# A change to a kernel

A Trainium2 kernel in raw Bass. Each change is traced through the code before it is run; then its result is given, and at the end why.

## The inputs

From the reference program:

~~~python
D_MODEL = 2048
BATCH = 1
SEQ = 256
DEPTH = 2
MIX_WIDTH = D_MODEL
A_HEAD_DIM = 64
A_WIDTH = 3 * D_MODEL // 8
A_Q_HEADS = A_WIDTH // A_HEAD_DIM
A_KV_HEADS = A_Q_HEADS // 3
A_GROUP = A_Q_HEADS // A_KV_HEADS
A_KV_WIDTH = A_KV_HEADS * A_HEAD_DIM
WINDOW = 128
ATTN_BLOCK = 128
ROPE_THETA = 500000.0
ROT_DIM = A_HEAD_DIM // 4
B_WIDTH = D_MODEL // 4
B_CONV_WIDTH = 31
C_HEAD_DIM = 128
C_HEADS = (MIX_WIDTH - A_WIDTH - B_WIDTH) // C_HEAD_DIM
C_WIDTH = C_HEADS * C_HEAD_DIM
C_CONV_WIDTH = 4
CHUNK = 64
EPS = 1e-6
MAX_POS_OFFSET = 4096
COL_SPLITS = (A_WIDTH, A_KV_WIDTH, A_KV_WIDTH, A_WIDTH,
              2 * B_WIDTH, B_WIDTH,
              3 * C_WIDTH, C_HEADS, C_HEADS, C_WIDTH)
IN_COLS = sum(COL_SPLITS)
EXPAND = 2
D_INNER = EXPAND * D_MODEL
PLE_DIM = 256
N_MIXERS = 2
POOL_WINDOWS = (2, 4, 8, 16)
N_POOL_GROUPS = len(POOL_WINDOWS)
POOL_GROUP_DIM = D_INNER // N_POOL_GROUPS
LRU_HEADS = 16
LRU_BLOCK = D_INNER // LRU_HEADS
CONV_WIDTH = 4
def setup_inputs(seed=0):
    out = dict(first_inputs(seed))
    for name, value in second_inputs(seed + 1).items():
        if name != "x":
            out[name + "_2"] = value
    return out
def setup_inputs(seed=0):
    import zlib
    import numpy as np
    out = dict(_drawn_inputs(seed))
    spreads = {}
    factors = {'norm_w': 2.894,
     'q_norm_w': 8.0,
     'k_norm_w': 8.0,
     'sinks': 18.051,
     'b_conv_b': 5.075,
     'b_ln_w': 8.0,
     'b_ln_b': 8.0,
     'b_pw_b': 6.482,
     'c_onorm_w': 5.056,
     'conv_b_2': 26.952,
     'lru_ba_2': 194.001,
     'lru_bx_2': 64.0,
     'g_ple_in_2': 32.84,
     'g_pre_2': 6.934,
     'g_post_2': 8.0,
     'pool_b_2': 8.0,
     'pool_scale_2': 8.0,
     'lru_wa_2': 4.732,
     'g_ple_out_2': 8.0}
    for name, (base, spread) in spreads.items():
        noise = np.random.default_rng([zlib.crc32(name.encode()), seed]).standard_normal(out[name].shape)
        drawn = base * np.exp(spread * noise) if base else spread * noise
        out[name] = __import__('jax').numpy.asarray(drawn.astype(out[name].dtype))
    for name, factor in factors.items():
        out[name] = (out[name] * factor).astype(out[name].dtype)
    return out
~~~

## The kernel

This version passes the check below. Parts that the changes do not touch are left out, as marked.

~~~python
import numpy as np
import concourse.bass as bass
from concourse import mybir
from contextlib import ExitStack
F32 = mybir.dt.float32
F32R = mybir.dt.float32r
I32 = mybir.dt.int32
ALU = mybir.AluOpType
ACT = mybir.ActivationFunctionType
AX = mybir.AxisListType
# ... lines 11 to 17 stand in the diff
NP = len(PIECES)
LNEXP = "natural_log_exp_and_others"
SEMS = ("warm", "head", "near", "tab", "pos", "xt0", "xt1", "xt2", "xt3", "xt4", "xt5", "xt6", "xt7", "xt8", "xt9", "w0", "w1", "w2", "w3", "w4", "saved", "back", "gpost0", "gpost1", "gpost2", "gpost3", "gple", "pT", "out",
        "chunk", "half", "norm_p", "dn_p", "cf_p", "at_p",
        "hi", "ev_a", "norm_a", "dn_a", "cf_a", "at_a", "y_a", "u_a", "step_a", "post_a",
        "lo", "ev_v", "norm_v", "dn_v", "cf_v", "at_v", "y_v", "x_v", "uc_v", "d_v", "z_v", "step_v", "post_v")
def piece(i):
    return range(sum(PIECES[:i]), sum(PIECES[:i + 1]))
def plan():
# ... lines 27 to 30 left out
    for i in range(NP):
        ch.append(("w_in", 0, piece(i)[0], PIECES[i], 2048, 512))
# ... lines 33 to 107 left out
    up = lambda m: ((i[:, None] // m) == (i[None, :] // m)) & ((i[:, None] % m) < m // 2) & ((i[None, :] % m) >= m // 2)
# ... lines 109 to 142 left out
class Signals:
    def __init__(self, nc, ctx):
        self.sem = {n: ctx.enter_context(nc.semaphore("s_" + n)) for n in SEMS}
        self.count = {}
        self.at = {}
        self.bank = {}
        self.final = False
    def up(self, name, *key, by=1):
        self.count[name] = self.count.get(name, 0) + by
        if not self.final:
            assert not key or (name, key) not in self.at, (name, key)
            self.at[name, key] = self.count[name]
        return self.sem[name], by
    def to(self, name, *key):
        return self.sem[name], self.at[name, key] if self.final else 1
# ... lines 158 to 168 left out
    def wait_ge(self, sem, value):
        if self.seen.get(id(sem), 0) < value:
            self.seen[id(sem)] = value
            self.e.wait_ge(sem, value)
def rest(n):
    for _ in range(n):
        yield
def sides_of():
# ... lines 177 to 183 left out
    def finish(g):
        while g in active:
            move(g)
    def begin(g, first=False):
        active.insert(0 if first else len(active), g)
        return g
    return begin, pump, finish
def program(nc, wall, tab, pos_d, pT_d, xin, xT_d, gpost_d, gplo_d, xsave, out):
    chunks = plan()
    NCH = len(chunks)
    AT, NT = column_table()
    split_at = [c for c in range(NCH) if chunks[c][0] in SPLIT]
    split_no = {c: s for s, c in enumerate(split_at)}
# ... lines 197 to 202 stand in the diff
        W = ctx.enter_context(nc.sbuf_tensor("W", [128, NRAW, SLOT], F32))
        WL = nc.alloc_sbuf_tensor_at("WL", [128, NRAW, SLOT], F32R, offset=nc.sbuf_base - 4 * NRAW * SLOT)
# ... lines 205 to 212 stand in the diff
            return nc.alloc_sbuf_tensor_at(name, shape, dt, offset=q_at + 4 * off)
        X = over("X", 10240, [128, 2, 2048])
        Y = over("Y", 0, [128, 16, 256])
        X0 = over("X0", 0, [128, 16, 256])
        SQ0 = over("SQ0", 4096, [128, 16, 256])
# ... lines 218 to 224 left out
        PS = ctx.enter_context(nc.psum_tensor("PS", [128, 4096], F32))
        K = Signals(nc, ctx)
        up, to = K.up, K.to
# ... lines 228 to 245 left out
        def bank(g, b):
            if g in POOL_G or g in LRU_G:
                return PS[:, 2048 * (g % 2) + 512 * b:2048 * (g % 2) + 512 * b + 512]
            if g in LAST_G:
                return PS[:, 1024 * (g % 4) + 512 * b:1024 * (g % 4) + 512 * b + 512]
            return PS[:, 1024 * (g % 2) + 512 * b:1024 * (g % 2) + 512 * b + 512]
# ... lines 252 to 257 left out
        ident, ones = tbl("ident"), tbl("ones")
# ... lines 259 to 273 left out
        HB = sc(16950, 1144).rearrange("p (m c) -> p m c", m=4)
        CFT = sc(16950, 1024)
# ... lines 276 to 279 left out
        ACC = QA[:, 2560:3584].rearrange("p (m c) -> p m c", m=4)
# ... lines 281 to 284 left out
        PTH = nc.alloc_sbuf_tensor_at("PTH", [128, 2, 256], F32R, offset=q_at - 4 * 512)
        ZT = Q[:, 8192:10240].rearrange("p (i c) -> p i c", i=8)
        PU, PA, PB = (Q[:, 18432 + 1088 * k:19520 + 1088 * k].rearrange("p (i c) -> p i c", i=4) for k in range(3))
        RAWL = Q[:, 14336:15372].rearrange("p (i c) -> p i c", i=4)
        UCS = (Q[:, 15372:16396], Q[:, 20512:21536])
# ... lines 290 to 295 stand in the diff
        ng = SM[:, 672:704]
        LEVELS = (4, 8, 16, 32, 64, 128)
        def rb(n):
            return RBT[:, :].unsqueeze(1).to_broadcast([128, n, 256])
        def hl_of(n, kt):
            return ("norm_v", n, "hl", kt | 1 if n in (1, 2) and kt < 12 else kt)
# ... lines 302 to 308 left out
        for c, ch in enumerate(chunks):
            count[ch[0], ch[1]] = c
        za_end = {}
        for c, (name, l, k0, nk, c0, n) in enumerate(chunks):
# ... lines 313 to 321 left out
        for c, (name, l, k0, nk, c0, n) in enumerate(chunks):
# ... lines 323 to 329 left out
        def sync(e, w):
            K_slot = [0]
            off = 0
            for c, (name, l, k0, nk, c0, n) in enumerate(chunks):
# ... lines 334 to 338 left out
                if c >= NRAW:
                    w.wait_ge(*to("chunk", c - NRAW))
                m = nk * n
                e.dma_start(W[:, c % NRAW, 0:m], wall[off:off + 128 * m].rearrange("(p f) -> p f", p=128)).then_inc(
# ... lines 343 to 349 left out
            for g in range(4):
                w.wait_ge(*to("x_v", "end", 1, g))
# ... lines 352 to 354 left out
        def tensor(e, w):
            begin, pump, finish = sides_of()
            here = {"c": 0, "g": 0, "s": 0}
            freed = [None] * 4
            def mm(o, l, r, start=True, stop=True):
                return e.matmul(o, l, r, start=start, stop=stop, skip_group_check=True)
            def side(key, *free):
                i = here["s"] % 4
                here["s"] += 1
                for f in freed[i] or ():
                    w.wait_ge(*to(*f))
                freed[i] = free
                K.bank[key] = i
                return PS[:, 2048 + 512 * i:2560 + 512 * i]
# ... lines 369 to 380 left out
            class Group:
                def __init__(self, src, ready, ncols, mode, nk):
# ... lines 383 to 385 left out
                    self.bank = [bank(self.g, b) for b in range(4 if mode == "wide" else 2)]
                def feed(self, kts=None, col=0, half=None, hi_first=False):
                    c = here["c"]
                    name, l, k0, nk, c0, n = chunks[c]
                    if c in split_no:
                        s = split_no[c] % NSPL
                        hi, lo = (v[:, i, 0:nk * n].rearrange("p (k n) -> p k n", k=nk)
                                  for v, i in ((WH, s), (WL, c % NRAW)))
                        if not hi_first:
                            w.wait_ge(*to("lo", c))
                    else:
                        raw = W[:, c % NRAW, 0:nk * n].rearrange("p (k n) -> p k n", k=nk)
                        w.wait_ge(*to(f"w{c % NRAW}", c))
                    if self.done == 0:
                        released(self.g)
                    kts = range(k0, k0 + nk) if kts is None else kts
                    for kl, kt in enumerate(kts):
                        for r in () if hi_first else self.ready(kt):
                            w.wait_ge(*to(*r))
                        x = self.src(kt)
                        x = x if isinstance(x, tuple) else (x[:, 0], x[:, 1], x) if c in split_no else x
                        if c not in split_no:
                            passes = ((raw, x),)
                        elif self.mode == "wide":
                            passes = ((lo, x[0]), (hi, x[2].rearrange("p k t -> p (k t)")))
                        else:
                            passes = ((lo, x[0]), (hi, x[1]), (hi, x[0]))
                        if hi_first:
                            passes = ((hi, x[0]), (lo, x[0]), (hi, x[1]))
                            w.wait_ge(*to("norm_a", 0, "hh", kt))
                        for n_p, (wt, s) in enumerate(passes):
# ... lines 417 to 421 left out
                            end = kl == nk - 1 and n_p == len(passes) - 1
# ... lines 423 to 435 left out
                            if end and half is None:
                                i.then_inc(*up("chunk", c))
                            elif end:
                                i.then_inc(*up("half", *half))
# ... lines 440 to 444 left out
                def halves(self, l):
                    c = here["c"]
                    name, _, k0, nk, c0, n = chunks[c]
                    hi, lo = (v[:, i, 0:nk * n].rearrange("p (k n) -> p k n", k=nk)
                              for v, i in ((WH, split_no[c] % NSPL), (WL, c % NRAW)))
                    w.wait_ge(*to("lo", c))
                    for j in range(2):
# ... lines 452 to 456 left out
                        i.then_inc(*(up("chunk", c) if j else up("half", "t0", l)))
# ... lines 458 to 470 left out
            def turn(n, i, *ready):
                both = [side(("norm", n, k), ("norm_a", n, "xt", k + 1) if n in (1, 2) and i < 3 else
                             ("norm_v", n, "hl", k + 1)) for k in (4 * i, 4 * i + 2)]
                if n < 3 or i:
                    w.wait_ge(*to(*ready))
                for t in range(2):
                    if n >= 3 and i == 0:
                        w.wait_ge(*(to(*ready) if t else to("x_v", "first", ready[1], ready[2])))
                    for k, b in zip((4 * i, 4 * i + 2), both):
# ... lines 480 to 482 left out
                        if t:
                            o.then_inc(*up("norm_p", n, k))
            def first_opening():
# ... lines 486 to 498 stand in the diff
                w.wait_ge(*to("norm_a", 0, "rb"))
                b = side(("norm", 0, "sm"), ("norm_v", 0, "sm"))
                for t in range(2):
                    o = e.transpose(b[:, 128 * t:128 * t + 128], RBT[:, 128 * t:128 * t + 128], ident)
                o.then_inc(*up("norm_p", 0, "sm"))
            def opening(n, *steps, mode="cm"):
                def factors():
                    yield from rest(13 if n == 4 else 11)
                    b = side(("norm", n, "rb"), ("norm_v", n, "rb"))
                    w.wait_ge(*to("norm_v", n, "diag"))
                    mm(b[:, 0:256], ones, SM[:, 704:960]).then_inc(*up("norm_p", n, "rb"))
                    yield
                g = Group(from_h, lambda kt: [hl_of(n, kt)], 512, mode, 16)
                if mode != "tm":
                    begin(factors())
# ... lines 514 to 517 left out
            def decays(l):
# ... lines 519 to 522 left out
                mm(b[:, 16:28], ones, gs[:, 12:24], start=False).then_inc(*up("dn_p", l, "gc"))
# ... lines 524 to 530 left out
            def delta_net(l):
                yield from rest(21 + 8)
                sq = sc(0, 3072)
                w.wait_ge(*to("dn_a", l, "sq"))
                for k in range(6):
                    b = side(("dn", l, "ss", k), ("dn_a", l, "ln", k))
                    mm(b, ones, sq[:, 512 * k:512 * k + 512]).then_inc(*up("dn_p", l, "ss", k))
# ... lines 538 to 556 left out
                lo, hi = slice(0, 64), slice(64, 128)
# ... lines 558 to 663 left out
                for k in range(2):
# ... lines 665 to 668 left out
                    i.then_inc(*up("dn_p", l, "wk", k))
# ... lines 670 to 695 left out
                for k in range(2):
                    b = side(("dn", l, "o", 1, k), ("dn_a", l, "o", 1, k))
                    for h in range(3 * k, 3 * k + 3):
                        o = b[:, 128 * (h % 3):128 * (h % 3) + 128]
                        hs = slice(128 * h, 128 * h + 128)
                        mm(o, SS[:, hs], CQ[:, of(1, h)], start=(h % 3 == 0), stop=False)
                        i = mm(o, VN[:, hs], DI[:, of(1, h)], start=False)
# ... lines 703 to 705 left out
                for k in range(3):
                    b = side(("dn", l, "on", k), ("dn_a", l, "on", k))
                    mm(b, ones, DI[:, 512 * k:512 * k + 512]).then_inc(*up("dn_p", l, "on", k))
# ... lines 709 to 723 stand in the diff
                q4 = QK.rearrange("p (t n d) -> p t n d", t=2, n=16)
                kr = KR.rearrange("p (t n r d) -> p t n r d", t=2, n=4, r=2)
                qt = QT.rearrange("p (i t) -> p i t", i=6)
# ... lines 727 to 729 left out
                for k in range(5):
                    b = side(("at", l, "qt", k), ("at_a", l, "qt", k))
# ... lines 732 to 862 left out
                    if g < 3:
                        load_u(g + 1)
                out_part(0, 3, halves=2)
# ... lines 866 to 885 stand in the diff
                            i.then_inc(*up("chunk", c))
                    here["c"] += 1
                    for _ in range(4):
                        pump()
                assert here["g"] + 1 == LRU_G[0]
                for i in range(2):
                    turn(4, i, "x_v", "end", 0, i)
                opening(4, *((i, "x_v", "end", 0, i) for i in (2, 3)))
# ... lines 894 to 926 left out
        def scalar(e, w):
            begin, pump, finish = sides_of()
            here = {"c": 0, "g": 0}
            past = []
            def act(o, a, f, *sig, lag=0, **k):
                if len(past) > lag:
                    w.wait_ge(*past[-1 - lag])
                sig = sig or ("step_a",)
                e.activation(o, a, f, **k).then_inc(*up(*sig))
                past.append((K.sem[sig[0]], K.count[sig[0]]))
            def lnexp():
                e.preload_act_table_set(LNEXP)
            def high(c):
# ... lines 940 to 942 left out
                w.wait_ge(*to(f"w{c % NRAW}", c))
                if s >= NSPL:
                    w.wait_ge(*to("chunk", split_at[s - NSPL]))
                e.activation(WH[:, s % NSPL, 0:m], W[:, c % NRAW, 0:m], ACT.Copy).then_inc(*up("hi", c))
# ... lines 947 to 952 left out
            def group(n):
# ... lines 954 to 956 left out
                w.wait_ge(*to("chunk", here["c"] - 1))
                return here["g"] - 1
            def sumsq(sid, i, scratch, v, ready):
                if i == 0 and sid > 1:
                    w.wait_ge(*to("norm_v", "sum", sid - 1))
# ... lines 962 to 967 left out
            def rstd(sid, o):
                w.wait_ge(*to("norm_v", "sum", sid))
# ... lines 970 to 983 left out
            def turned(n, k, dst, *name):
                w.wait_ge(*to("norm_p", n, k))
# ... lines 986 to 988 left out
            def upper(n, i):
                if n:
                    w.wait_ge(*to("chunk", H_END[n]))
                for k in (4 * i, 4 * i + 2):
                    turned(n, k, HH, "hh")
            def entry(n):
                def upper_of(k, after):
                    w.wait_ge(*to("chunk", free_h[n, after]))
# ... lines 997 to 1026 left out
            def taps(l, i, n, g):
# ... lines 1028 to 1031 left out
                for m in range(4 * i, 4 * i + n):
                    wk = AT["c_conv_w"] + 72 * l + 54 + m
# ... lines 1034 to 1056 left out
            def delta_net(l):
# ... lines 1058 to 1094 left out
                for k in range(2):
                    w.wait_ge(*to("dn_p", l, "wk", k))
# ... lines 1097 to 1120 left out
            def conformer(l, g):
                yield
                w.wait_ge(*to("ev_v", g))
                act(Y[:, 6:10, :], Y[:, 6:10, :], ACT.Tanh, "cf_a", l, "th", scale=0.5, bias=0.0)
                yield from rest(4)
                w.wait_ge(*to("cf_v", l, "hb"))
                for m in range(4):
                    wk = TB[:, AT["b_conv_w"] + 124 * l + 120 + m:AT["b_conv_w"] + 124 * l + 121 + m]
                    act(ACC[:, m, :], HB[:, m, 30:286], ACT.Identity, *(("cf_a", l, "acc") if m == 3 else ()),
                        scale=wk, bias=tb("b_conv_b", 4 * l + m), lag=m)
# ... lines 1131 to 1137 stand in the diff
                act(rs, sbank("cf", l, "var")[:, 0:256], ACT.Ln, "cf_a", l, "ln", scale=1.0 / 512, bias=tb("eps"))
                act(rs, rs, ACT.Exp, "cf_a", l, "rs", scale=-0.5, bias=0.0)
                w.wait_ge(*to("cf_v", l, "nrm"))
                for m in range(4):
                    act(ACC[:, m, :], ACC[:, m, :], ACT.Silu, *(("cf_a", l, "silu") if m == 3 else ()),
                        scale=tb("b_ln_w", 4 * l + m), bias=tb("b_ln_b", 4 * l + m), lag=m)
                yield
            def attention(l):
# ... lines 1146 to 1148 left out
                act(SQ, QK, ACT.Square, "at_a", l, "sq")
# ... lines 1150 to 1195 left out
            def block1(l):
# ... lines 1197 to 1203 left out
                else:
# ... lines 1205 to 1219 left out
                    w.wait_ge(*to("norm_p", 0, "rb"))
# ... lines 1221 to 1226 left out
                if not l:
                    w.wait_ge(*to("norm_v", "rope"))
                    act(ROPE, ROPE, ACT.Sin, "norm_a", "rope")
                if not l:
                    w.wait_ge(*to("norm_v", 0, "sm"))
# ... lines 1232 to 1305 left out
            def pool_layer():
                def windows(g, i):
# ... lines 1308 to 1310 left out
                    if g:
                        w.wait_ge(*to("chunk", mix_end[g - 1]))
# ... lines 1313 to 1334 left out
                for g in range(4):
# ... lines 1336 to 1346 left out
                    for i in range(2):
# ... lines 1348 to 1351 left out
                        if g:
                            w.wait_ge(*to("chunk", oend))
# ... lines 1354 to 1359 left out
            def lru_layer():
                def evict_gates(n, gi):
                    if n > 1:
                        w.wait_ge(*to("y_v", "lru", n - 2, 0))
                    for k, (dst, bias) in enumerate(((LRU[n % 2][0], "lru_ba_2"), (LRU[n % 2][1], "lru_bx_2"))):
                        if k:
                            w.wait_ge(*to("chunk", gate_chunk[n]))
                        else:
                            w.wait_ge(*to("half", "gate", n))
# ... lines 1369 to 1373 left out
                def chain(n):
# ... lines 1375 to 1393 left out
                    for k in range(parts):
                        j0 = 4 * (n % 2) + m * k
                        w.wait_ge(*to("z_v", n, k))
                        if n > 1 and k == 0 and n // 2 > 0:
                            w.wait_ge(*to("chunk", o_end[n // 2 - 1]))
# ... lines 1399 to 1404 left out
                for i in range(2):
                    sumsq(6, i, JUNK, X, ("x_v", "end", 0, i))
                tick()
                upper(4, 3)
                for i in (2, 3):
                    sumsq(6, i, JUNK, X, ("x_v", "end", 0, i))
                rstd(6, SM[:, 10:12])
                w.wait_ge(*to("step_v", "ng"))
                e_ = SM[:, 960:992]
                act(e_, ng, ACT.Abs)
                act(e_, e_, ACT.Exp, "step_a", "c8", scale=-1.0, bias=0.0)
# ... lines 1416 to 1422 stand in the diff
                        w.wait_ge(*to("step_v", "ig", n - 2))
                    for m in range(4):
                        i = 4 * n + m
# ... lines 1426 to 1431 stand in the diff
                        gi = group(4)
                        first_sums(lambda b: RAWL[:, 2 * b:2 * b + 2, 3:259], gi, ("uc_v", n - 1))
                    else:
                        gi = skip(2)
                    begin(first_tap(n, gi))
                load_u(0)
                ch = None
                def load_z(n):
# ... lines 1440 to 1442 left out
                    return begin(gate(ZT[:, 4 * (n % 2):4 * (n % 2) + 4, :], gi, "u_a", "lz", n))
# ... lines 1444 to 1467 left out
            def post(l, n):
                rstd(3 + 4 * l, SM[:, 12:14])
                for i in range(4):
# ... lines 1471 to 1473 left out
                    if i in (0, 2):
                        w.wait_ge(*to("half", l, i))
                    else:
                        w.wait_ge(*to("chunk", here["c"] - 1))
# ... lines 1478 to 1502 left out
                for i in range(3):
# ... lines 1504 to 1506 left out
                    if i == 0:
                        w.wait_ge(*to("norm_v", "sum", 4 + 4 * l))
# ... lines 1509 to 1511 left out
                w.wait_ge(*to("half", "t0", l))
                sigmoid(3, 0, gi)
                w.wait_ge(*to("chunk", here["c"] - 1))
# ... lines 1515 to 1526 left out
        def vector(e, w):
            begin, pump, finish = sides_of()
# ... lines 1529 to 1538 left out
            def tt(o, a, b, op, *sig, lag=0):
                before(lag)
                e.tensor_tensor(o, a, b, op).then_inc(*after(sig))
            def stt(o, a, s, b, op0, op1, *sig, lag=0):
                before(lag)
                e.scalar_tensor_tensor(out=o, in0=a, scalar=s, in1=b, op0=op0, op1=op1).then_inc(*after(sig))
# ... lines 1545 to 1562 left out
            def low(c):
# ... lines 1564 to 1566 left out
                w.wait_ge(*to("hi", c))
                e.tensor_tensor(WL[:, c % NRAW, 0:m], W[:, c % NRAW, 0:m], WH[:, s % NSPL, 0:m].bitcast(F32),
                                ALU.subtract).then_inc(*up("lo", c))
# ... lines 1570 to 1575 left out
            def group(n):
# ... lines 1577 to 1579 left out
                w.wait_ge(*to("chunk", here["c"] - 1))
                return here["g"] - 1
            def group_ahead(n):
                for _ in range(n - 1):
                    tick()
                w.wait_ge(*to("chunk", here["c"]))
# ... lines 1586 to 1590 left out
            def total(sid):
                w.wait_ge(*to("norm_a", "ss", sid, *((2, 1) if sid in (5, 9) else (3, 1))))
                if sid > 1:
                    w.wait_ge(*to("norm_a", "rstd", sid - 1))
                reduce(SM[:, 8:10], SM[:, 0:8].rearrange("p (t g) -> p t g", t=2), ALU.add, "norm_v", "sum", sid)
            gain = {0: AT["norm_w"], 1: AT["norm_w"] + 16, 2: AT["g_pre_2"], 3: AT["g_ple_in_2"],
                    4: AT["g_pre_2"] + 16, 5: AT["g_ple_in_2"] + 16}
            def lower(n, i):
                for k in range(4 * i, 4 * i + 4):
                    w.wait_ge(*to("norm_a", n, "hh", k | 1))
# ... lines 1601 to 1603 left out
            def lower_x(i):
                for j, k in enumerate(piece(i)):
                    w.wait_ge(*to("norm_a", 0, "hh", k))
                    stt(HL[:, k, :], X0[:, k, :], TB[:, gain[0] + k:gain[0] + k + 1], HH[:, k, :].bitcast(F32),
                        ALU.mult, ALU.subtract, "norm_v", 0, "hl", k, lag=j)
            def add_squares(k, n, i):
                w.wait_ge(*to("norm_a", 0, "sq", i))
                tt(SQ0[:, 0:n, :], SQ0[:, 0:n, :], SQ0[:, k:k + n, :], ALU.add)
            def entry(n):
                def lower_of(k):
                    w.wait_ge(*to("norm_a", n, "hh", k + 1))
# ... lines 1615 to 1629 left out
            def first_opening():
# ... lines 1631 to 1642 left out
                w.wait_ge(*to("norm_a", 0, "rb"))
                w.wait_ge(*to("chunk", here["c"] - 1))
                return here["g"] - 1
            def opening(n, sid):
# ... lines 1647 to 1653 left out
                w.wait_ge(*to("norm_a", "rstd", sid))
# ... lines 1655 to 1659 left out
                w.wait_ge(*to("norm_p", n, "rb"))
                copy(RBT[:, :], sbank("norm", n, "rb")[:, 0:256], "norm_v", n, "rb")
                tick()
                here["g"] += 1
                w.wait_ge(*to("chunk", here["c"] - 1))
                return here["g"] - 1
            def scaled(dst, g, nb=2):
                for b in range(nb):
                    tt(dst(b), pair(bank(g, b)), rb(2), ALU.mult, *(("ev_v", g) if b == nb - 1 else ()), lag=b)
            def summed(dst, g):
                w.wait_ge(*to("ev_a", g))
                for b in range(2):
                    tt(dst(b), dst(b), sums(g, b, 1), ALU.add, lag=b)
                for b in range(2):
                    tt(dst(b), dst(b), rb(2), ALU.mult, *(("ev_v", g) if b else ()), lag=1)
            def rope_tables():
                posf, ang, kk = SM[:, 12:14], SM[:, 16:32], SM[:, 32:48]
# ... lines 1677 to 1682 stand in the diff
                C3 = float(np.float32(2 * np.pi - 6.28125 - float(np.float32(2 * np.pi - 6.28125))))
# ... lines 1684 to 1692 stand in the diff
                    ts(dst, dst, add, lim, ALU.add, ALU.min)
                    ts(dst, dst, -lim, None, ALU.max, None, *(("norm_v", "rope") if shift else ()))
            def softplus(o, x, s, n, *ready):
                e_, z, q = s[:, 0:n], s[:, n:2 * n], s[:, 2 * n:3 * n]
                w.wait_ge(*to(*ready))
                ts(z, e_, 2.0, None, ALU.add, None)
# ... lines 1699 to 1703 left out
                for k in (15, 13, 11, 9, 7, 5, 3):
                    stt(e_, e_, 1.0 / k, q, ALU.add, ALU.mult)
                yield
                stt(e_, e_, 1.0, z, ALU.add, ALU.mult)
                ts(e_, e_, 2.0, None, ALU.mult, None)
                stt(o, x, 0.0, e_, ALU.max, ALU.add)
            def taps(l, i, n):
# ... lines 1711 to 1713 left out
                for k in range(3):
                    for m in range(n):
                        wk = TB[:, wo + 18 * k + 4 * i + m:wo + 18 * k + 4 * i + m + 1]
                        end = ("dn_v", l, "tap", i) if k == 2 and m == n - 1 else ()
# ... lines 1718 to 1744 left out
            def delta_net(l):
# ... lines 1746 to 1825 left out
                stt(OC, OC, TB[:, AT["c_onorm_w"] + l:AT["c_onorm_w"] + l + 1], KD, ALU.mult, ALU.mult)
# ... lines 1827 to 1829 left out
            def conformer(l):
                wo = AT["b_conv_w"] + 124 * l
                yield from rest(3)
                yb = Y[:, 6:10, :]
                w.wait_ge(*to("cf_a", l, "th"))
                ts(yb, yb, 0.5, 0.5, ALU.mult, ALU.add)
                tt(HB[:, :, 30:286], HB[:, :, 30:286], yb, ALU.mult, "cf_v", l, "hb")
                yield from rest(4)
                w.wait_ge(*to("cf_a", l, "acc"))
# ... lines 1839 to 1855 stand in the diff
            def attention(l):
                qk3 = QK.rearrange("p (n d) -> p n d", d=64)
                w.wait_ge(*to("at_a", l, "sq"))
                reduce(sm[:, 0:32], SQ.rearrange("p (n d) -> p n d", d=64), ALU.add, "at_v", l, "ss")
# ... lines 1860 to 1874 left out
                w.wait_ge(*to("norm_a", "rope"))
# ... lines 1876 to 1942 left out
            def ysplit(l, k, lag):
                w.wait_ge(*to("y_a", l, k))
                tt(HL[:, k:k + 2, :], Y[:, k:k + 2, :], HH[:, k:k + 2, :].bitcast(F32), ALU.subtract, "y_v", l, k,
                   lag=lag)
            def block1(l):
                zero(HB[:, :, 0:30])
# ... lines 1949 to 1956 stand in the diff
                    copy(SM[:, 10:12], sbank("norm", 0, "sm")[:, 0:256:128], "norm_v", 0, "sm")
                cf = begin(conformer(l))
                zero(RAW[:, :, 0:3])
                g = group(4)
                for t in range(2):
                    for k in range(2):
                        dst = gs[:, 120 + 12 * k:132 + 12 * k].rearrange("p (h t) -> p h t", h=6)
                        ts(dst[:, :, t], bank(g, t)[:, 256 + 6 * k:262 + 6 * k], SM[:, 10 + t:11 + t], None, ALU.mult,
                           None, *(("ev_v", g) if t and k else ()), lag=2 * t + k)
                dc = begin(decays(l), first=True)
                for i in range(5):
                    g = group(4 if i < 4 else 2)
                    scaled(lambda b: RAW[:, 4 * i + 2 * b:4 * i + 2 * b + 2, 3:259], g, 2 if i < 4 else 1)
                    begin(taps(l, i, 4 if i < 4 else 2))
# ... lines 1971 to 1987 left out
                w.wait_ge(*to("cf_a", l, "zb"))
# ... lines 1989 to 2011 left out
            def lower_pt(l):
                w.wait_ge(*to("u_a", "pT", l))
                tt(PTL[:, :, :], PT, PTH[:, :, :].bitcast(F32), ALU.subtract, "d_v", "pT", l)
            def out_part(l, g, halves=1):
                for hf in range(halves):
                    if halves == 2 and hf:
                        finish(here["last"])
                    for i in range(4):
# ... lines 2020 to 2032 left out
                        if final:
                            w.wait_ge(*to("norm_a", "ss", 3 + 4 * l, i, 1))
# ... lines 2035 to 2037 left out
            def pool_layer():
                def windows(g, i):
# ... lines 2040 to 2055 left out
                    w.wait_ge(*to("u_a", "d", g, i))
# ... lines 2057 to 2059 left out
                def scales(g, i):
                    yield from rest(4)
                    w.wait_ge(*to("u_a", "z", g, i))
# ... lines 2063 to 2078 left out
                for g in range(4):
# ... lines 2080 to 2087 left out
                    for i in range(2):
                        gi = group(2)
                        finish(here["z"])
                        for j in range(4):
                            n = 4 * i + j
                            w.wait_ge(*to("ev_a", gi))
                            stt(MIX[:, j, :], bank(gi, j)[:, 256:512], tb("pool_b_2", 8 * g + n), MIX[:, j, :],
                                ALU.add, ALU.add, lag=j)
                        tt(ZT[:, 4 * i:4 * i + 4, :], MIX, ZT[:, 4 * i:4 * i + 4, :], ALU.mult, "ev_v", gi)
                        w.wait_ge(*to("y_a", "pool", g, i))
                        tt(YL[:, 4 * i:4 * i + 4, :], ZT[:, 4 * i:4 * i + 4, :],
                           YH[:, 4 * i:4 * i + 4, :].bitcast(F32), ALU.subtract, "y_v", "pool", g, i)
                    if g < 3:
                        load_u(g + 1)
                here["last"] = None
                out_part(0, 3, halves=2)
            def lru_layer():
# ... lines 2105 to 2119 stand in the diff
                    m = 4 // parts
                    cut = [slice(256 * m * k, 256 * m * (k + 1)) for k in range(parts)]
                    UC = UCS[n % 2]
                    v3 = lambda ap: ap.rearrange("p (i c) -> p i c", i=m)
# ... lines 2124 to 2126 left out
                    for k, c_ in enumerate(cut):
                        w.wait_ge(*to("step_a", "sq", n, k))
                        stt(TA[:, c_], SQ2[:, c_], 1.0, TA[:, c_], ALU.add, ALU.mult)
# ... lines 2130 to 2132 left out
                    for k, c_ in enumerate(cut):
                        w.wait_ge(*to("step_a", "rt", n, k))
                        tt(IG[:, c_], IG[:, c_], TA[:, c_], ALU.mult)
                        for j in range(m * k, m * (k + 1)):
                            js = slice(256 * j, 256 * j + 256)
# ... lines 2138 to 2149 stand in the diff
                        tt(YL[:, js, :], ZT[:, js, :], YH[:, js, :].bitcast(F32), ALU.subtract, "y_v", "lru", n, k)
                    yield
                def decay_rates():
                    yield from rest(23)
# ... lines 2154 to 2156 left out
                ts(ng, TB[:, AT["lru_L_2"]:AT["lru_L_2"] + 32], -1.0, None, ALU.mult, None, "step_v", "ng")
                zero(RAWL[:, :, 0:3])
                scaled(lambda b: RAWL[:, 2 * b:2 * b + 2, 3:259], opening(4, 6))
                cv = begin(conv(0))
                begin(decay_rates())
# ... lines 2162 to 2184 left out
            def post(l, n):
                w.wait_ge(*to("norm_a", "rstd", 3 + 4 * l))
# ... lines 2187 to 2216 left out
                def gained(i, t):
                    v = E[:, t, 512 * i:512 * i + 512]
                    if i < 3:
                        w.wait_ge(*to("norm_a", "ss", 5 + 4 * l, i, t))
# ... lines 2221 to 2235 left out
                w.wait_ge(*to("norm_a", "rstd", 5 + 4 * l))
# ... lines 2237 to 2273 left out
def kernel(**inputs):
# ... lines 2275 to 2282 left out
    total = sum(128 * nk * n for _, _, _, nk, _, n in ch)
    wall = np.empty(total, np.float32)
    off = 0
    for name, l, k0, nk, c0, n in ch:
# ... lines 2287 to 2315 left out
~~~

## The check

Each version is built for the chip and then run in the instruction-level simulator with its race detector on. The run must end, and the outputs must be finite and agree with the reference within bounds. A version can fail by a data race, a semaphore race, a deadlock, NaN or inf, wrong values, a read of memory that it has not written, or a refusal by the build. The simulator fills memory that was never written with NaN and refuses most reads of bytes that still belong to an earlier tile.

## Change 1, to the kernel above

~~~diff
--- before.py
+++ after.py
@@ -11,7 +11,7 @@
 T = 256
 NRAW = 5
 NSPL = 4
-SPLIT = ("w_in", "w_vba", "w_out", "w_in_2", "w_out_2", "w_ple_gate_2", "w_ple_2", "pool_w_2")
+SPLIT = ("w_in", "w_vba", "w_out", "w_in_2", "w_out_2", "w_ple_gate_2", "w_ple_2", "pool_w_2", "lru_w")
 SLOT = 2048
 WARM = 8
 PIECES = (1, 1, 1, 1, 2, 2, 2, 2, 2, 2)
@@ -197,6 +197,7 @@
     ctx = ExitStack()
     with ctx:
         TB = ctx.enter_context(nc.sbuf_tensor("TB", [128, NT], F32))
+        tb_at = nc.sbuf_base - 4 * NT
         SM = ctx.enter_context(nc.sbuf_tensor("SM", [128, 1056], F32))
         POSI = ctx.enter_context(nc.sbuf_tensor("POSI", [128, 8], I32))
         RBT = ctx.enter_context(nc.sbuf_tensor("RBT", [128, 256], F32))
@@ -205,8 +206,9 @@
         WH = ctx.enter_context(nc.sbuf_tensor("WH", [128, NSPL, SLOT], F32R))
         H = ctx.enter_context(nc.sbuf_tensor("H", [128, 16, 2, 256], F32R))
         HH, HL = (H[:, :, k, :] for k in range(2))
+        UL1 = ctx.enter_context(nc.sbuf_tensor("UL1", [128, 2, 256], F32R))
         QA = ctx.enter_context(nc.sbuf_tensor("QA", [128, 3584], F32))
-        NQ = 22320
+        NQ = 22304
         Q = ctx.enter_context(nc.sbuf_tensor("Q", [128, NQ], F32))
         q_at = nc.sbuf_base - 4 * NQ
         def over(name, off, shape, dt=F32):
@@ -290,6 +292,10 @@
         ucs = [v.rearrange("p (i c) -> p i c", i=4) for v in UCS]
         LRU = (tuple(Q[:, 16396 + 1024 * k:17420 + 1024 * k] for k in range(3)),
                tuple(QA[:, 1024 * k:1024 * k + 1024] for k in range(3)))
+        u_at = tb_at + 4 * (-(-AT["b_conv_w"] // 8) * 8)
+        UH = nc.alloc_sbuf_tensor_at("UH", [128, 4, 256], F32R, offset=u_at)
+        UL = (nc.alloc_sbuf_tensor_at("UL0", [128, 2, 256], F32R, offset=u_at + 4 * 1024),
+              UL1)
         MIX = QA[:, 0:1024].rearrange("p (j t) -> p j t", j=4)
         SQ2 = Q[:, 19468:20492]
         c8 = SM[:, 640:672]
@@ -486,13 +492,17 @@
                 g = Group(from_h, lambda kt: [hl_of(0, kt)], 512, "cm", 16)
                 for _ in range(NP):
                     g.feed(hi_first=True)
+                def total():
+                    yield from rest(1)
+                    b = side(("norm", 0, "rb"), ("norm_a", 0, "rb"))
+                    w.wait_ge(*to("norm_v", 0, "sq"))
+                    for k in range(2):
+                        o = mm(b[:, 0:256], ones, SQ0[:, k, :], start=(k == 0), stop=(k == 1))
+                    o.then_inc(*up("norm_p", 0, "rb"))
+                    yield
                 g = Group(from_h, lambda kt: [hl_of(0, kt)], 512, "cm", 16)
-                g.feed()
-                b = side(("norm", 0, "rb"), ("norm_a", 0, "rb"))
-                w.wait_ge(*to("norm_v", 0, "sq"))
-                for k in range(2):
-                    o = mm(b[:, 0:256], ones, SQ0[:, k, :], start=(k == 0), stop=(k == 1))
-                o.then_inc(*up("norm_p", 0, "rb"))
+                begin(total())
+                g.feed(hi_first=True)
                 g.all()
             def factors():
                 w.wait_ge(*to("near"))
@@ -709,15 +719,13 @@
             def conformer(l):
                 yield from rest(157)
                 b = side(("cf", l, "mu"), ("cf_v", l, "mu"))
-                w.wait_ge(*to("cf_v", l, "taps"))
-                for m in range(4):
-                    i = mm(b[:, 0:256], ones, ACC[:, m, :], start=(m == 0), stop=(m == 3))
-                i.then_inc(*up("cf_p", l, "mu"))
-                yield from rest(6)
+                w.wait_ge(*to("cf_v", l, "sum"))
+                mm(b[:, 0:256], ones, CFT[:, 0:256]).then_inc(*up("cf_p", l, "mu"))
+                yield from rest(7)
                 b = side(("cf", l, "var"), ("cf_a", l, "ln"))
-                w.wait_ge(*to("cf_a", l, "sq"))
-                for m in range(4):
-                    i = mm(b[:, 0:256], ones, CFT[:, 256 * m:256 * m + 256], start=(m == 0), stop=(m == 3))
+                w.wait_ge(*to("cf_v", l, "sqs"))
+                for m in range(2):
+                    i = mm(b[:, 0:256], ones, CFT[:, 256 * m:256 * m + 256], start=(m == 0), stop=(m == 1))
                 i.then_inc(*up("cf_p", l, "var"))
                 yield
             def attention(l):
@@ -866,20 +874,22 @@
             def lru_layer():
                 def gates(n):
                     c = here["c"]
-                    ucv = ucs[n % 2]
-                    w.wait_ge(*to(f"w{c % NRAW}", c))
-                    w.wait_ge(*to("uc_v", n))
+                    hi, lo = (v[:, i, :].rearrange("p (k n) -> p k n", k=8)
+                              for v, i in ((WH, split_no[c] % NSPL), (WL, c % NRAW)))
+                    w.wait_ge(*to("lo", c))
+                    w.wait_ge(*to("uc_v", "lo", n))
                     g = here["g"]
                     here["g"] += 1
                     released(g)
                     for k0 in (0, 4):
-                        wt = W[:, c % NRAW, :].rearrange("p (k n) -> p k n", k=8)[:, k0:k0 + 4, :]
                         for kl in range(2):
                             for h in range(2):
-                                for j in range(2):
-                                    i = mm(bank(g, k0 // 2 + h)[:, 256 * j:256 * j + 256],
-                                           wt[:, 2 * h + kl, 128 * j:128 * j + 128], ucv[:, 2 * h + kl, :],
-                                           start=(kl == 0 and j == 0), stop=(kl == 1))
+                                uh, ul = UH[:, 2 * h + kl, :], UL[h][:, kl, :]
+                                for n_p, (wt, s) in enumerate(((lo, uh), (hi, ul), (hi, uh))):
+                                    for j in range(2):
+                                        i = mm(bank(g, k0 // 2 + h)[:, 256 * j:256 * j + 256],
+                                               wt[:, k0 + 2 * h + kl, 128 * j:128 * j + 128], s,
+                                               start=(kl == 0 and n_p == 0 and j == 0), stop=(kl == 1 and n_p == 2))
                         if k0 == 0:
                             i.then_inc(*up("half", "gate", n))
                         else:
@@ -1131,7 +1141,7 @@
                 yield from rest(153)
                 w.wait_ge(*to("cf_v", l, "mu"))
                 act(CFT, ACC.rearrange("p m c -> p (m c)"), ACT.Square, "cf_a", l, "sq")
-                yield from rest(4)
+                yield from rest(5)
                 rs = CFT[:, 0:256]
                 lnexp()
                 w.wait_ge(*to("cf_p", l, "var"))
@@ -1416,7 +1426,7 @@
                 gate_chunk, o_end = {}, {}
                 wo = AT["conv_w_2"] + 96
                 def first_tap(n, gi):
-                    yield from rest(9)
+                    yield from rest(6)
                     w.wait_ge(*to("ev_v", gi))
                     if n > 1:
                         w.wait_ge(*to("chunk", gate_chunk[n - 2]))
@@ -1426,6 +1436,11 @@
                         act(ucs[n % 2][:, m, :], RAWL[:, m, 3:259], ACT.Identity,
                             *(("u_a", "uc", n) if m == 3 else ()), scale=TB[:, wo + i:wo + i + 1],
                             bias=tb("conv_b_2", i), lag=m)
+                    yield from rest(45 if n in (3, 5) else 15)
+                    w.wait_ge(*to("uc_v", n))
+                    if n:
+                        w.wait_ge(*to("chunk", gate_chunk[n - 1]))
+                    act(UH[:, :, :], ucs[n % 2], ACT.Copy, "u_a", "uh", n)
                     yield
                 def load_u(n):
                     if n:
@@ -1677,6 +1692,7 @@
                 w.wait_ge(*to("near"))
                 w.wait_ge(*to("pos"))
                 copy(posf, POSI[:, 0:2])
+                yield
                 for t in range(2):
                     ts(ang[:, 8 * t:8 * t + 8], tbl("invf", 8), posf[:, t:t + 1], None, ALU.mult, None)
                 C1, C2 = 6.28125, float(np.float32(2 * np.pi - 6.28125))
@@ -1684,9 +1700,11 @@
                 MAGIC = 12582912.0
                 lim = 3.1415925
                 for shift, add, dst in ((0.0, 0.0, ROPE[:, 0:16]), (0.25, float(np.float32(np.pi / 2)), ROPE[:, 16:32])):
+                    yield
                     ts(kk, ang, float(1 / (2 * np.pi)), shift, ALU.mult, ALU.add)
                     ts(kk, kk, MAGIC, None, ALU.add, None)
                     ts(kk, kk, -MAGIC, None, ALU.add, None)
+                    yield
                     stt(dst, kk, -C1, ang, ALU.mult, ALU.add)
                     stt(dst, kk, -C2, dst, ALU.mult, ALU.add)
                     stt(dst, kk, -C3, dst, ALU.mult, ALU.add)
@@ -1839,17 +1857,21 @@
                 for k in range(30):
                     for m in range(4):
                         wk = TB[:, wo + 4 * k + m:wo + 4 * k + m + 1]
-                        end = ("cf_v", l, "taps") if k == 29 and m == 3 else ()
-                        stt(ACC[:, m, :], HB[:, m, k:k + 256], wk, ACC[:, m, :], ALU.mult, ALU.add, *end,
-                            lag=3 if k else m)
+                        stt(ACC[:, m, :], HB[:, m, k:k + 256], wk, ACC[:, m, :], ALU.mult, ALU.add, lag=3 if k else m)
                         yield
                         if 4 * k + m < 28:
                             yield
+                half = CFT[:, 0:512]
+                tt(half.rearrange("p (m c) -> p m c", m=2), ACC[:, 0:2, :], ACC[:, 2:4, :], ALU.add)
+                tt(half[:, 0:256], half[:, 0:256], half[:, 256:512], ALU.add, "cf_v", l, "sum")
                 yield from rest(2)
                 w.wait_ge(*to("cf_p", l, "mu"))
                 stt(ACC, sbank("cf", l, "mu")[:, 0:256].unsqueeze(1).to_broadcast([128, 4, 256]), -1.0 / 512, ACC,
                     ALU.mult, ALU.add, "cf_v", l, "mu")
-                yield from rest(4)
+                yield from rest(2)
+                w.wait_ge(*to("cf_a", l, "sq"))
+                tt(half, half, CFT[:, 512:1024], ALU.add, "cf_v", l, "sqs")
+                yield from rest(3)
                 w.wait_ge(*to("cf_a", l, "rs"))
                 tt(ACC, ACC, CFT[:, 0:256].unsqueeze(1).to_broadcast([128, 4, 256]), ALU.mult, "cf_v", l, "nrm")
                 yield
@@ -1949,8 +1971,10 @@
                 g = opening(l, l) if l else first_opening()
                 scaled(lambda b: HB[:, 2 * b:2 * b + 2, 30:286], g)
                 if not l:
-                    rope_tables()
+                    rp = begin(rope_tables())
                 g = group(4)
+                if not l:
+                    finish(rp)
                 scaled(lambda b: Y[:, 6 + 2 * b:8 + 2 * b, :], g)
                 if not l:
                     w.wait_ge(*to("norm_p", 0, "sm"))
@@ -2105,15 +2129,20 @@
                 wo = AT["conv_w_2"]
                 def conv(n):
                     ucv = ucs[n % 2]
-                    yield from rest(10)
+                    yield from rest(6)
                     w.wait_ge(*to("u_a", "uc", n))
                     for k in range(3):
-                        yield from rest(4)
+                        yield from rest((4, 3, 5)[k])
                         for m in range(4):
                             i = 4 * n + m
                             wk = TB[:, wo + 32 * k + i:wo + 32 * k + i + 1]
                             stt(ucv[:, m, :], RAWL[:, m, k:k + 256], wk, ucv[:, m, :], ALU.mult, ALU.add,
                                 *(("uc_v", n) if k == 2 and m == 3 else ()), lag=3 if k else m)
+                    yield from rest(36 if n in (3, 5) else 6)
+                    w.wait_ge(*to("u_a", "uh", n))
+                    for h in range(2):
+                        tt(UL[h][:, :, :], ucv[:, 2 * h:2 * h + 2, :], UH[:, 2 * h:2 * h + 2, :].bitcast(F32),
+                           ALU.subtract, *(("uc_v", "lo", n) if h else ()), lag=h)
                 def chain(n, gi):
                     R, IG, TA = LRU[n % 2]
                     parts = 2 if n == 7 else 1
@@ -2138,12 +2167,12 @@
                             before(j - m * k)
                             e.tensor_tensor_scan(TA[:, js], R[:, js], IG[:, js], 0.0, ALU.mult, ALU.add).then_inc(
                                 *after(()))
-                    yield from rest(6 if n == 7 else 0)
+                    yield from rest(6 if n == 7 else 0 if n == 6 else 2)
                     w.wait_ge(*to("u_a", "lz", n))
                     for k, c_ in enumerate(cut):
                         zv = ZT[:, j0 + m * k:j0 + m * (k + 1), :]
                         tt(zv, zv, v3(TA[:, c_]), ALU.mult, "z_v", n, k)
-                    yield from rest(8 if n < 6 else 13 if n == 6 else 2)
+                    yield from rest(6 if n < 6 else 13 if n == 6 else 2)
                     for k in range(parts):
                         js = slice(j0 + m * k, j0 + m * (k + 1))
                         w.wait_ge(*to("y_a", "lru", n, k))
~~~

### Trace

Step 1. The diff, in order.
- `SPLIT` gains `"lru_w"`: its chunks enter `split_at`/`split_no` and use `WH` and `WL`.
- `tb_at` is the start of `TB`. `UL1` adds 2048 B per partition and `NQ` drops by 16 columns (64 B).
- `UH` (1024 columns) and `UL0` (512 columns) are laid over `TB` from `b_conv_w`.
- PE `first_opening`: the `rb` sum becomes generator `total`, and one more feed takes `hi_first=True`.
- Conformer: PE sums 1 and 2 slices instead of 4 and 4. Keys `sum` and `sqs` are new, `taps` is gone.
- PE `gates`: three passes from `UH`/`UL`, waiting `lo` and `uc_v lo n`.
- Scalar: one rest changes in the conformer, and `first_tap` gains the `UH` copy.
- Vector: `rope_tables` is a generator, the conformer gets pre-sums, `conv` gets the `UL` subtraction, `chain` rests change.

Step 2. Space. Visible: SM 4224, POSI 32, RBT 1024, W 40960, WH 32768, H 32768, UL1 2048, QA 14336, Q 22304*4 = 89216; total 217376 B. `TB` is 4*NT and NT is left out. 224 KiB is 229376 B, leaving 12000 B, so NT up to 3000 if nothing is reserved. The prior visible sum is 215392, already above the roughly 208 KiB figure that reserves scratch, so this build does not reserve the full 16 KiB. The net growth is 1984 B. The total cannot be closed from the printed lines.

Step 3. The trimmed `Q` tail. Printed users: `UCS[1]` ends at 21536, `PB` at 18432+3*1088 = 21696, `SQ2` at 20492. All are below 22304. The base of `sc` is left out. `UL1` stands before `QA`, and `PTH` at `q_at - 4*512` still falls on the last 512 columns of `QA`. `WL` is computed straight after `W`. No printed overlay spans the insertion.

Step 4. `UH`/`UL0` over the table. Does `lru_layer` still read table columns there? It reads `conv_w_2`, `conv_b_2`, `lru_ba_2`, `lru_bx_2`, `lru_L_2`, `ones`, `ident`, `eps` and gains. Their order in `column_table` is left out. `b_conv_w` holds 248 columns for two layers, and its own readers sit in `block1`, finished before the LRU. The start is rounded up to 8 columns, so the base is 32-byte aligned relative to `tb_at`. The remaining columns, at least 1288, stay unverified.

Step 5. `total` in `first_opening`. Does anything wait on `norm_p 0 rb` before it is issued? PE later waits `norm_a 0 rb` after `g.all()`. The old code issued the sum after one full feed, which itself needed `lo` of that chunk. The generator takes two moves. Pumping inside `feed`/`all` is in left-out lines, but other side generators rely on it. The side bank is outside the group banks (columns 2048 up). The new `hi_first` feed waits `norm_a 0 hh kt`, and `lower_x` waits the same key for every k, so all 16 exist. Its order changes only among passes (hi,x0), (lo,x0), (hi,x1). The `lo` wait for this mode sits in lines 417 to 421, already used by the ten earlier feeds.

Step 6. Conformer pre-sum. `CFT` and `HB` share `sc(16950,...)`, so writing `half` destroys tap inputs. The first `tt` has lag 0, hence it waits for the last tap. Scalar's read of `HB` ended before `cf_a acc`, which vector waited on. The second `tt` adds halves and raises `sum`. PE waits it and multiplies `ones` by 256 columns holding ACC0+ACC2+ACC1+ACC3, the old total.

Step 7. Then scalar writes all of `CFT` with the square. Could PE still be reading `CFT[:, 0:256]`? Vector waits `cf_p mu` before the op that raises `cf_v mu`, and scalar waits `cf_v mu`; ordered. Vector waits `cf_a sq`, adds columns 512:1024 into 0:512 and raises `sqs`. PE reads two slices with start at m=0 and stop at m=1. Scalar overwrites `rs` only after `cf_p var`. Numbers and order hold. `taps` had one printed waiter, PE, now replaced.

Step 8. `rope_tables`. It has five yields, thus six moves, and `finish(rp)` comes after `group(4)`, which waits on a PE chunk. Can scalar stall on `norm_v rope` while PE needs its `hi`? Scalar's next wait after the `Sin` is `norm_v 0 sm`, and vector raises that after the same `group(4)` and the `Y` scaling. No scalar chunk work stands between the two waits, so scalar had to be far enough ahead already. No cycle arises.

Step 9. `gates` arithmetic. The chunk is 8*256 = 2048 columns. For k0=0, h=0, kl=0: lo*uh on j=0 with start, j=1 without start. On trn2 `first_mm` clears the bits of the whole bank, so j=1 overwrites and later passes add. For k0=4 the weight index is 4+2h+kl and banks are 2 and 3. Each bank gets one start. The last matmul is kl=1, h=1, n_p=2, j=1, and PE completes matmuls in order, so one signal covers them. `UL[h][:, kl, :]` matches source slice 2h+kl.

Step 10. Hazards on `UH`. For n=0, `uc_v 0` precedes the copy. For n=3, scalar waits `uc_v 3` and `chunk gate_chunk[2]`. That gate waited `uc_v lo 2`, raised after vector read `UH`, so both PE and vector readers are finished. `UL(n)` is written after `u_a uh n`, which followed the same chunk wait. PE `gates(n)` waits `uc_v lo n`, covering both `UL` writes (h=1 raises it, on a strict FIFO engine) and `UH`.

Step 11. `ucs[n%2]` reuse. `first_tap(n)` waits `gate_chunk[n-2]` and `step_v ig n-2`. The first follows `uc_v lo n-2`, so the subtraction has read it; the second covers the chain read. `UH` copy n-2 precedes `uh n-2`, which vector waited on. The last trip, n=7, follows the same chain.

Step 12. Weight slots. `low(c)` waits `hi`, `high(c)` waits the split chunk four earlier, and `W` waits `chunk c-5`. Dense split chunks already run this way in `w_in`. Possible cycle: `high` of a later chunk waits for gate chunk n while the `UH` copy n sits behind it on scalar. The rests (15 or 45 on scalar, 6 or 36 on vector) decide this, as they decide whether `gate_chunk[n-1]` exists when read. The tick lines and the loop are left out. Separate values for n in (3, 5) fit those trips crossing the output chunks.

Step 13. Operands. `UH` and `UL` are F32R outputs of scalar and vector in SBUF, read by PE as F32R against F32R weights, and by vector through `.bitcast(F32)`. These are the forms `WH`/`WL` already use.

Step 14. No printed line gives a fault. The riskiest access is the single-buffered `UH` rewrite, closed by `w.wait_ge(*to("chunk", gate_chunk[n - 1]))`. The remaining risk lies in queue order around the gates and in the hidden table layout and space. The forecast is a pass, with deadlock as the next candidate.

Verdict before the run: it passes the check (chance of passing: 75 in 100).

### Result

The version failed with a data race.

~~~text
RaceCondition: Single-core race (core 0)
READ(WH) without proper synchronization with prior op WRITE(WH) which is Activation instruction #39, but this READ is only synchronized with Activation instructions through #37.
Prior Instruction I-20079 : ACT Activation wait:S[s_chunk]>=7 out=[dt.float32r@WH_set+4096:[[8192, 128], [1, 2048]]] in=[dt.float32@W_set:[[10240, 128], [1, 2048]], 0, 1, 0] func=ActivationFunctionType.Copy  update:S[s_hi]++1
Current Instruction I-1143 :  PE Matmult out=[dt.float32@PS_set+1024:[[4096, 128], [1, 256]]] in=[dt.float32r@H_set:[[8192, 128], [1, 256]], dt.float32r@WH_set+4096:[[8192, 128], [1, 128]]] start_tensor_calc=True stop_tensor_calc=False tile_size=(128, 128) tile_position=(0, 0) 
~~~

## Trying a fix

The PE matmul I-1143 reads WH+4096, slot 2, while ordered only after Activation #37; Activation #39, I-20079, writes that slot. Its input W+0 and its wait `s_chunk>=7` fit chunk 10: 10 % 4 = 2, 10 % 5 = 0, and `high(10)` waits for chunk 6, the seventh. `NP` is 10, so this is the feed the change gave `hi_first=True`. That mode skips the opening `lo` wait and starts with `(hi, x[0])`, ordered only by `norm_a 0 hh kt`. For chunks 0 to 9 the `hh` of their piece likely follows `high(c)` on scalar; for chunk 10 the old `hh` of kt 0 says nothing of `hi 10`. A repair must supply `hi c` before the first pass. Placed in `feed`, it covers every such feed and keeps the new pass order; `gates` already waits `lo`.

~~~diff
--- before.py
+++ after.py
@@ -398,6 +398,5 @@
                         hi, lo = (v[:, i, 0:nk * n].rearrange("p (k n) -> p k n", k=nk)
                                   for v, i in ((WH, s), (WL, c % NRAW)))
-                        if not hi_first:
-                            w.wait_ge(*to("lo", c))
+                        w.wait_ge(*to("hi" if hi_first else "lo", c))
                     else:
                         raw = W[:, c % NRAW, 0:nk * n].rearrange("p (k n) -> p k n", k=nk)
~~~

The wait on `hi 10` orders the PE read after Activation #39. For chunks 0 to 9 it adds nothing that the race-free order did not hold, and the old feed's `lo 10` already implied `hi 10`, so a new deadlock there is unlikely. No space changes. The remaining risk is what this early stop hid: the pump position of `total`, the `UH`/`UL0` overlay on `TB`, and the queue order of the LRU gates on scalar. Chance of passing: 82 in 100.

The patched version passed the check.

The run confirms that with a wait for `hi c` before the first pass the whole version passes; the patched version was not run on a chip. The patch cures the fault and keeps the early start ahead of `lo`, the new pass order and every other hunk. That the wait adds no needed order for chunks 0 to 9 is inferred: their feeds already read `WH` in the first pass with no `lo` wait at the start, and the kernel above passed the race detector. The scalar lines that give this order are left out. No other printed feed needs mending.

## Why change 1 failed

The deciding rule is the message's: a read must be synchronised with the prior write of the same bytes. Before the change the removed `g.feed()` waited for `lo`, and `low(c)` itself waits `to("hi", c)`, so PE was behind the copy through vector.

A chip would be exposed too (not run). The Trainium skill's architecture overview says engines run in parallel, meet only through semaphores, and that unsynchronised access to the same memory is a real hazard. PE could multiply by old or half-written weights.

The trace in hindsight. Step 5 went wrong. It treated the move to `hi_first` as a change of order: "Its order changes only among passes (hi,x0), (lo,x0), (hi,x1)". The printed `if not hi_first:` also drops a wait.

The step had just noted that all sixteen `hh` signals exist, which was the warning sign: signals raised for earlier work cannot report a new copy. It also placed the `lo` wait in left-out lines and reasoned from the ten earlier feeds. Even a `lo` wait before the second pass comes too late for the first.

Listing the writer of each operand, `WH` by `high(c)` with signal `hi`, against the waits left would have shown the gap. Step 14's "No printed line gives a fault" falls with it. The trace named no other fault, and the patched version showed none.

To carry over. When a call is switched to a mode that skips a wait, list each operand's writer and the wait that still covers it for this particular chunk. A signal raised for earlier work may satisfy the remaining wait without ordering the new write.
